# A change to a kernel

A Trainium2 kernel in raw Bass. Each change is traced through the code before it is run; then its result is given, and at the end why.

## The inputs

From the reference program:

~~~python
D_MODEL = 1024
BATCH = 1
SEQ = 1024
DEPTH = 1
DEC_BATCH = 1
DEC_SEQ = 64
PAST_LEN = 512
CHUNK = 64
Q_BLOCK = 128
N_MEM = 256
EPS = 1e-6
BRANCH_W = D_MODEL // 2
N_BRANCH = 3
SB_HEADS = 8
SB_DIM = BRANCH_W // SB_HEADS
SB_W = SB_HEADS * SB_DIM
GLA_HEADS = 4
GLA_DK = 64
GLA_DV = BRANCH_W // GLA_HEADS
GLA_K = GLA_HEADS * GLA_DK
GLA_V = GLA_HEADS * GLA_DV
GLA_RANK = 16
GLA_TAU = 16.0
MEM_HEADS = 4
MEM_DIM = BRANCH_W // MEM_HEADS
MEM_W = MEM_HEADS * MEM_DIM
SPLITS = (SB_W, SB_W, SB_W, GLA_K, GLA_K, GLA_V, GLA_RANK, GLA_V, MEM_W, N_BRANCH * D_MODEL)
IN_W = SB_W * 3 + GLA_K * 2 + GLA_V * 2 + GLA_RANK + MEM_W + N_BRANCH * D_MODEL
N_GROUPS = 4
EXPERTS_PER_GROUP = 8
N_EXPERTS = N_GROUPS * EXPERTS_PER_GROUP
TOP_K = 2
D_EXPERT = D_MODEL // 2
MOE_BLOCK = 128
kernel_name = 'hybrid_stream_sb_gla_hmoe_step'
~~~

The reference program's inputs, by name, type and shape:

~~~text
x_prompt: float32 [1, 1024, 1024]
x_sample: float32 [1, 64, 1024]
mem_prompt: float32 [1, 256, 1024]
cache_sb_k: float32 [1, 1, 512, 8, 64]
cache_sb_v: float32 [1, 1, 512, 8, 64]
state_gla: float32 [1, 1, 4, 64, 128]
cache_mem_k: float32 [1, 1, 256, 4, 128]
cache_mem_v: float32 [1, 1, 256, 4, 128]
norm_mix: float32 [1, 1024]
w_in: float32 [1, 1024, 6672]
w_gla_a2: float32 [1, 16, 256]
b_gla_a: float32 [1, 256]
gla_norm: float32 [1, 512]
norm_mem: float32 [1, 1024]
w_mem_kv: float32 [1, 1024, 1024]
w_branch: float32 [1, 3, 512, 1024]
w_out: float32 [1, 1024, 1024]
norm_ffn: float32 [1, 1024]
w_coarse: float32 [1, 1024, 4]
b_coarse: float32 [1, 4]
w_fine: float32 [1, 4, 1024, 8]
b_fine: float32 [1, 4, 8]
w_e_gate: float32 [1, 32, 1024, 512]
w_e_up: float32 [1, 32, 1024, 512]
w_e_down: float32 [1, 32, 512, 1024]
norm_final: float32 [1024]
~~~

## The kernel

This version passes the check below. Parts that the changes do not touch are left out, as marked.

~~~python
from contextlib import ExitStack
import concourse.bass as bass
from concourse import mybir
F32 = mybir.dt.float32
F32R = mybir.dt.float32r
I32 = mybir.dt.int32
U32 = mybir.dt.uint32
ACT = mybir.ActivationFunctionType
ALU = mybir.AluOpType
AX = mybir.AxisListType
P = 128
D = 1024
KC = D // P
SEQ, DEC = 1024, 64
T = SEQ + DEC
NT = 9
FULL = SEQ // P
GROUPS = [(0, 384), (384, 384), (768, 320)]
WIDE = [(0, 512), (512, 512), (1024, 64)]
PAST, NMEM, CH = 512, 256, 64
EPS = 1e-6
# ... lines 22 to 27 left out
NG, EPG, NE = 4, 8, 32
DE = 512
MAIN = 128
OVER = (2 * T) // (MAIN + 1)
SLOTS = (NE + OVER) * P
def rows_of(t):
    return P if t < FULL else DEC
class Stage(ExitStack):
# ... lines 36 to 39 left out
    def semaphore(self, name):
# ... lines 41 to 45 left out
class Stream:
    def __init__(self, nc, ctx, name, groups, wst, whi, wlo):
# ... lines 48 to 51 left out
        s = lambda n: ctx.semaphore(f"{name}_{n}")
        self.loaded = [s(f"loaded{i}") for i in range(3)]
        self.high, self.low = s("high"), s("low")
        self.product, self.drained, self.passed = s("product"), s("drained"), s("passed")
    def end(self, j):
        return sum(self.groups[:j + 1])
    def load(self, sp, it, j, src):
        sp.wait_ge(self.low, self.nb * it + j + 1)
        sp.sem_inc(self.passed, 1)
        sp.dma_start(self.wst[j % 3][:, :, :], src).then_inc(self.loaded[j % 3], 16)
    def split_high(self, act, it, j):
        act.wait_ge(self.loaded[j % 3], 16 * (self.nb // 3 * it + j // 3 + 1))
        before = self.end(j - 3) + self.per if j >= 3 else self.end(j + self.nb - 3)
# ... lines 65 to 70 left out
    def project(self, pe, it, j, xhi, xlo, groups, banks, only=None):
        pe.wait_ge(self.low, self.nb * it + j + 4)
        for g, (c0, n) in enumerate(groups):
# ... lines 74 to 76 left out
            three_pass(self.nc, banks[g][:, 0:n], [
                (self.whi[j % 3][:, k, :], self.wlo[j % 3][:, k, :], xhi[:, k, c0:c0 + n], xlo[:, k, c0:c0 + n])
                for k in range(KC)]).then_inc(self.product, 1)
    def drain(self, act, it, j, g):
        act.wait_ge(self.product, self.per * (it + 1) + self.end(j - 1) + g + 1)
def three_pass(nc, out, parts):
    for i, (wh, wl, xh, xl) in enumerate(parts):
        nc.tensor.matmul(out, wl, xh, start=(i == 0), stop=False)
        nc.tensor.matmul(out, wh, xl, start=False, stop=False)
        last = nc.tensor.matmul(out, wh, xh, start=False, stop=(i == len(parts) - 1))
    return last
def build(nc, io, stop_after=99):
    top = ExitStack()
    xp = io["x_prompt"].rearrange("b t d -> (b t) d")
# ... lines 91 to 97 stand in the diff
    uid = [0]
    def at(name, shape, dt, off):
        uid[0] += 1
        return nc.alloc_sbuf_tensor_at(f"{name}_{uid[0]}", shape, dt, offset=BASE + off)
    BASE = 16512
    psum = [top.enter_context(nc.psum_tensor(f"bank{i}", [P, 512], F32)) for i in range(8)]
    PA, PB, TB, Z0, Z1, A0, A1, OB = psum
    TW = T * 4
    XH, XL = 0, KC * TW
    OS = 2 * KC * TW
    OG, OM = OS + 4 * TW, OS + 8 * TW
    RING = OS + 12 * TW
    CON = RING + 9 * 4096
# ... lines 111 to 120 left out
    ident = at("ident", [P, P], F32, CON)
# ... lines 122 to 124 left out
    stat = at("stat", [P, 64], F32, CON + 2048)
# ... lines 126 to 128 left out
    def sems(ctx, prefix, names):
        return [ctx.semaphore(f"{prefix}_{n}") for n in names.split()]
    def norm_block(tag, tiles, gain, hi, lo, off, first):
        with Stage(nc) as ctx:
            xt = [at("xt", [P, D], F32, off + 4096 * i) for i in range(2)]
            xn = [at("xn", [P, D], F32, off + 8192 + 4096 * i) for i in range(2)]
            sq = at("sq", [P, D], F32, off + 16384)
            gb = at("gb", [P, D], F32, off + 20480)
            *loaded, gain_in, const, squared, inverted, rooted, normed, turned, high, low = sems(
# ... lines 138 to 152 left out
            def _(sp):
                sp.dma_start(gb[:, :], gain.partition_broadcast(P)).then_inc(gain_in, 16)
                def body(n, turn, u, rows, tile):
                    sp.wait_ge(normed, n + 1)
                    src = tile[0] if tile else xp[bass.ds(n * P, P), :]
                    sp.dma_start(xt[u][0:rows, :], src).then_inc(loaded[u], 16)
# ... lines 159 to 174 left out
            def _(act):
                def body(n, turn, u, rows, tile):
                    act.wait_ge(loaded[u], turn * 16 + 16)
                    act.wait_ge(normed, n + 2)
                    nc.scalar.activation(sq[0:rows, :], xt[u][0:rows, :], ACT.Square,
                                         scale=D ** -0.5, accum_out=stat[0:rows, 0:1]).then_inc(squared, 1)
                    act.wait_ge(inverted, n + 1)
                    nc.scalar.activation(stat[0:rows, 2:3], stat[0:rows, 1:2], ACT.Sqrt).then_inc(rooted, 1)
                    for q in range(2):
                        b = banks[2 * u + q]
                        act.wait_ge(turned, 2 * n + q + 1)
                        c0 = n * P if first else tile[2]
                        dst = hi[:, 4 * q:4 * q + 4, bass.ds(c0, rows)]
# ... lines 188 to 191 left out
            def _(ve):
# ... lines 193 to 195 left out
                def body(n, turn, u, rows, tile):
# ... lines 197 to 199 left out
                    nc.vector.reciprocal(stat[0:rows, 1:2], stat[0:rows, 1:2]).then_inc(inverted, 1)
                    ve.wait_ge(rooted, n + 1)
                    nc.vector.scalar_tensor_tensor(out=xn[u][0:rows, :], in0=xt[u][0:rows, :],
                                                   scalar=stat[0:rows, 2:3], in1=gb[0:rows, :],
                                                   op0=ALU.mult, op1=ALU.mult).then_inc(normed, 1)
# ... lines 205 to 215 left out
            def _(pe):
                pe.wait_ge(const, 1)
                def body(n, turn, u, rows, tile):
                    pe.wait_ge(normed, n + 3)
                    for q in range(2):
# ... lines 221 to 225 left out
                        last.then_inc(turned, 1)
# ... lines 227 to 246 left out
    for half in (1, 0):
# ... lines 248 to 254 left out
    with Stage(nc) as ctx:
        st = Stream(nc, ctx, "b", [3, 3, 3], wst, whi, wlo)
        turned, copied, stored, scored, logged, split, masked, summed, subbed, weighed, cut, used, added, \
            out_read, passed = sems(ctx, "sb", "turned copied stored scored logged split masked summed subbed "
# ... lines 259 to 266 left out
        def _(sp):
            sp.sem_inc(stored, 64)
            for j, c0 in enumerate((C_SQ, C_SK, C_SV)):
                st.load(sp, 0, j, w_in_k[:, :, c0:c0 + P])
            with sp.Fori(0, 4) as hp:
# ... lines 272 to 274 left out
                for q, (nat, dst, dsts) in enumerate(((kn, kout, kouts), (vn, vout, vouts))):
                    sp.wait_ge(copied, 6 * hp + 3 * q + 4)
                    sp.dma_start(dst[:, :, bass.ds(hp * P, P)], nat[:, 0:FULL, :]).then_inc(stored, 16)
# ... lines 278 to 281 left out
        def _(pe):
            pe.sem_inc(st.product, st.per)
            pe.sem_inc(used, 2)
            with pe.Fori(0, 4) as hp:
# ... lines 286 to 298 left out
                for i in range(NS + 5):
                    if i < NS:
                        half, j, u, lo = steps[i]
# ... lines 302 to 305 left out
                    if 3 <= i < NS + 3:
                        a = i - 3
                        half, j, u, lo = steps[a]
# ... lines 309 to 322 left out
                    if i >= 5:
                        a = i - 5
                        half, j, u, lo = steps[a]
# ... lines 326 to 337 left out
        def _(act):
# ... lines 339 to 343 left out
            def drain(hp, j, dst, scale):
                for g, (c0, n) in enumerate(GROUPS):
                    st.drain(act, hp, j, g)
                    nc.scalar.activation(dst[:, c0:c0 + n], pbanks[g][:, 0:n], ACT.Copy,
                                         scale=scale).then_inc(st.drained, 1)
            with act.Fori(0, 4) as hp:
# ... lines 350 to 355 left out
                for i in range(NS + 4):
                    if i < NS:
                        half, j, u, lo = steps[i]
# ... lines 359 to 365 left out
                    if i >= 4:
                        a = i - 4
                        half, j, u, lo = steps[a]
# ... lines 369 to 375 left out
        def _(ve):
# ... lines 377 to 383 left out
            with ve.Fori(0, 4) as hp:
# ... lines 385 to 401 left out
                for i in range(NS + 5):
                    if 2 <= i < NS + 2:
                        a = i - 2
                        half, j, u, lo = steps[a]
# ... lines 406 to 414 left out
                    if 3 <= i < NS + 3:
                        a = i - 3
                        half, j, u, lo = steps[a]
# ... lines 418 to 420 left out
                    if i >= 5 and steps[i - 5][1] == 0 and steps[i - 5][2] == 1:
                        half = steps[i - 5][0]
# ... lines 423 to 427 left out
        def _(pool):
            pool.sem_inc(added, 4)
            with pool.Fori(0, 4) as hp:
                for i in range(2, NS + 4):
                    if i < NS + 2 and diag[i - 2]:
                        a = i - 2
                        half, j, u, lo = steps[a]
# ... lines 435 to 437 left out
                    if 3 <= i < NS + 3:
                        a = i - 3
                        half, j, u, lo = steps[a]
# ... lines 441 to 448 left out
                    if i >= 4 and diag[i - 4]:
                        a = i - 4
                        half, j, u, lo = steps[a]
# ... lines 452 to 457 left out
    NB = PAST // P + 1
# ... lines 459 to 599 left out
    o2 = R3 + 5 * TW
# ... lines 601 to 613 left out
    with Stage(nc) as ctx:
        st = Stream(nc, ctx, "g", [3] * 6, wst, whi, wlo)
        consts, small, ranked, w2_ready, shifted, ln_done, scanned, grown, decayed, shrunk, fell, qd_ready, ke_ready, \
            kd_ready, turned, copied, updated, states, paired, kept, outed, squared, moved, summed, rooted, gated, \
            done, stored, passed, st_in0, st_in1 = sems(
# ... lines 619 to 737 left out
        def _(act):
            nc.scalar.preload_act_table_set("natural_log_exp_and_others")
            act.sem_inc(st.drained, 2)
            def drain(p, j, dst, scale=1.0):
                for g, (c0, n) in enumerate(GROUPS):
                    st.drain(act, p, j, g)
                    nc.scalar.activation(dst[:, c0:c0 + n], pb2(j)[g][:, 0:n], ACT.Copy,
                                         scale=scale).then_inc(st.drained, 1)
            with act.Fori(0, 2) as p:
# ... lines 747 to 767 left out
                for u in range(2):
# ... lines 769 to 780 left out
                    for g, (c0, n) in enumerate(WIDE):
                        nc.scalar.activation(osq[:, c0:c0 + n], [Z0, Z1, TB][g][:, 0:n], ACT.Ln,
                                             scale=1.0 / P, bias=stat[:, 10:11])
# ... lines 784 to 786 left out
        def _(ve):
# ... lines 788 to 794 left out
            with ve.Fori(0, 2) as p:
# ... lines 796 to 833 left out
                for u in range(2):
# ... lines 835 to 838 left out
                    for c in range(NCH):
# ... lines 840 to 842 left out
                        src, dst = (c, c + 1) if c < 16 else (17, 18)
# ... lines 844 to 885 left out
    with Stage(nc) as ctx:
        st = Stream(nc, ctx, "mm", [3, 1, 1], wst, whi, wlo)
        cache_in, turned, copied, scored, peaked, expd, scaled, outed, out_read, stored, passed = sems(
# ... lines 889 to 923 left out
        def _(pe):
# ... lines 925 to 928 left out
            def body(h, project, split):
# ... lines 930 to 948 left out
                def weigh(g):
                    c0, n = WIDE[g]
                    pe.wait_ge(copied, 7 * h + [5, 7, 8][g])
                    src = mn if g < 2 else cm
# ... lines 953 to 991 left out
        def _(act):
            act.sem_inc(st.drained, 2)
            act.sem_inc(out_read, 1)
            def drain(h, j, g):
                dst, scale = ((mqT, P ** -0.5), (mkT, 1.0), (mvT, 1.0))[j]
                c0, n = GROUPS[g] if j == 0 else (0, NMEM)
                st.drain(act, h, j, g)
                nc.scalar.activation(dst[:, c0:c0 + n], mbanks[j][g][:, 0:n], ACT.Copy, scale=scale).then_inc(st.drained, 1)
# ... lines 1000 to 1005 left out
            def body(h, project, split):
                between = {1: ((0, 0), (0, 1)), 2: ((0, 2),), 3: ((1, 0),), 4: ((2, 0),)}
                for q in range(5):
                    act.wait_ge(peaked, 5 * h + q + 1)
                    act.wait_ge(copied, 7 * h + 2 + q)
                    for i, t in enumerate(pairs[q]):
                        r = rows_of(t)
                        last = nc.scalar.activation(pt[q % 2][0:r, i, :], QB[q][0:r, i * NMEM:(i + 1) * NMEM], ACT.Exp,
                                                    bias=nbias[0:r, 2 * q + i:2 * q + i + 1],
                                                    accum_out=stat[0:r, 2 * q + i:2 * q + i + 1])
# ... lines 1016 to 1026 left out
        def _(ve):
            ve.sem_inc(st.low, 3)
            ve.sem_inc(copied, 1)
            ve.sem_inc(stored, 32)
# ... lines 1031 to 1033 left out
            def body(h, project, split):
# ... lines 1035 to 1040 left out
                def scale(a):
                    r, k = (P, 2) if a < 4 else (DEC, 1)
                    ve.wait_ge(expd, 5 * h + a + 1)
                    nc.vector.reciprocal(stat[0:r, 16 + 2 * a:16 + 2 * a + k], stat[0:r, 2 * a:2 * a + k])
                    ve.drain()
                    for i in range(k):
                        last = nc.vector.tensor_scalar(pt[a % 2][0:r, i, :], pt[a % 2][0:r, i, :],
                                                       stat[0:r, 16 + 2 * a + i:17 + 2 * a + i], None, ALU.mult)
                    last.then_inc(scaled, 1)
                def turn(q):
                    ve.wait_ge(turned, 7 * h + 3 + q)
                    n = 2 * P if q < 4 else DEC
                    src = TB[:, :].rearrange("p (m c) -> p m c", m=2)[:, :, 0:n]
                    nc.vector.tensor_copy(pT[:, :, 2 * q * P:2 * q * P + n], src).then_inc(copied, 1)
                for q in range(4):
                    peak(q)
                ve.wait_ge(turned, 7 * h + 1)
                nc.vector.tensor_copy(cmT[:, :], TB[:, 0:NMEM]).then_inc(copied, 1)
                scale(0)
                ve.wait_ge(stored, 32 * h + 32)
                ve.wait_ge(turned, 7 * h + 2)
                nc.vector.tensor_copy(mn[:, :, :].rearrange("p a b -> p (a b)"), TB[:, :]).then_inc(copied, 1)
# ... lines 1063 to 1072 left out
    mixT = at("mixT", [P, KC, T], F32, R2)
# ... lines 1074 to 1079 left out
    with Stage(nc) as ctx:
        st = Stream(nc, ctx, "e", [3, 3, 3], wst, whi, wlo)
        w0, w1_, w2_, branched, weighed, passed, cleared = sems(ctx, "mx", "w0 w1 w2 branched weighed passed cleared")
# ... lines 1083 to 1088 left out
        def _(sp):
            with sp.Fori(0, KC) as d:
                for n in range(3):
                    st.load(sp, d, n, w_in_k[:, :, bass.ds(C_GT + n * D + d * P, P)])
                    sp.wait_ge(branched, 9 * d + 3 * n + 3)
                    sp.sem_inc(passed, 1)
                    sp.dma_start(wb[n][:, :, :], wbr[n, :, :, bass.ds(d * P, P)]).then_inc(wsem[n], 16)
        @block.gpsimd
        def _(pool):
            nc.gpsimd.memset(nil[:, :], 0.0)
            pool.drain()
            with pool.Fori(0, OVER) as b:
                dst = ysd[bass.ds(b * P + NE * P, P), :].rearrange("p (a c) -> p a c", c=256)
                pool.dma_start(dst, nil[:, :].unsqueeze(1).to_broadcast([P, D // 256, 256])).then_inc(cleared, 16)
            pool.wait_ge(cleared, 16 * OVER)
# ... lines 1104 to 1131 left out
        def _(ve):
# ... lines 1133 to 1136 left out
            with ve.Fori(0, KC) as d:
                for n in range(3):
                    for g, (c0, m) in enumerate(GROUPS):
# ... lines 1140 to 1142 left out
                        if n == 0:
                            nc.vector.tensor_tensor(mixT[:, d, c0:c0 + m], sg[g][:, 0:m], b, ALU.mult).then_inc(weighed, 1)
                        else:
                            nc.vector.tensor_tensor(tm[(3 * n + g) % 2][:, 0:m], sg[g][:, 0:m], b, ALU.mult).then_inc(weighed, 1)
                            ve.drain()
                            nc.vector.tensor_tensor(mixT[:, d, c0:c0 + m], mixT[:, d, c0:c0 + m],
                                                    tm[(3 * n + g) % 2][:, 0:m], ALU.add)
                    with ve.If(d < KC - 1):
# ... lines 1151 to 1153 left out
    wdd = io["w_e_down"][0, :, :, :].rearrange("e (p k) n -> e p k n", p=P)
    wo_s = at("wo_s", [P, KC, D], F32, 0)
    wo_h = at("wo_h", [P, KC, D], F32R, 32768)
    wo_l = at("wo_l", [P, KC, D], F32R, 65536)
    f = 98304
# ... lines 1159 to 1165 stand in the diff
    wr = at("wr", [P, KC, NG + NE], F32, f + 49152)
    f = f + 49152 + 1152
    br = at("br", [P, NG + NE], F32, f)
    lgc = at("lgc", [P, 8], F32, f + 160)
    lgf = at("lgf", [P, NE], F32, f + 192)
    top8 = at("top8", [P, 16], F32, f + 320)
    idx8 = at("idx8", [P, 16], U32, f + 384)
    idf = at("idf", [P, 8], F32, f + 448)
# ... lines 1174 to 1180 left out
    oh = at("oh", [P, 2, NT, NE], F32, f)
    rank = at("rank", [P, NT, NE], F32, f + 2304)
# ... lines 1183 to 1200 left out
    sq = at("sq", [P, D], F32, f)
    slot = at("slot", [P, NT, NE], F32, f + 4096)
# ... lines 1203 to 1210 left out
    wts = at("wts", [P, NT, 2], F32, K0)
    sidx = [at("sidx", [P, NT], I32, K0 + 96 + 64 * k) for k in range(2)]
# ... lines 1213 to 1215 left out
    with Stage(nc) as ctx:
        w_in_s, gains, split_h, split_l, x0, x1, mhigh, mlow, hdone, sq_done, inverted, rooted, ndone, mixed, turned, ncopied, \
            logged, early, argued, expd, picked, ranked, taken, stored, consts, filled, scat, counted, found, ready, saved = sems(
# ... lines 1219 to 1241 left out
        def _(sp):
# ... lines 1243 to 1248 left out
            sp.dma_start(gb[:, :], io["norm_ffn"][0, :].partition_broadcast(P)).then_inc(gains, 16)
            sp.dma_start(br[:, 0:NG], io["b_coarse"][0, :].partition_broadcast(P)).then_inc(gains, 16)
            sp.dma_start(br[:, NG:NG + NE], io["b_fine"][0, :, :].rearrange("g e -> (g e)").partition_broadcast(P)).then_inc(gains, 16)
            def body(n, turn, u, rows):
                sp.wait_ge(hdone, n + 1)
                sp.sem_inc(ready, 1)
                src = xs[:, :] if isinstance(n, int) else xp[bass.ds(n * P, P), :]
                sp.dma_start(xt[u][0:rows, :], src).then_inc(xsem[u], 16)
            each(sp, body)
            sp.wait_ge(split_l, KC)
# ... lines 1259 to 1262 left out
        def _(pool):
            nc.gpsimd.iota(ioti[:, :], [[1, NE]], base=0, channel_multiplier=0)
            nc.gpsimd.iota(thri[:, :], [[1, OVER]], base=0, channel_multiplier=0)
            nc.gpsimd.iota(tok[:, :], [[P, NT]], base=0, channel_multiplier=1)
            nc.gpsimd.memset(zfill[:, :], 0)
            nc.gpsimd.memset(oh[:, :, :, :], 0.0)
            nc.gpsimd.memset(rank[:, FULL, :], 0.0)
            nc.gpsimd.memset(ohs[:, :], 0.0)
            nc.gpsimd.memset(zero32[:, :], 0.0)
            nc.gpsimd.memset(lgc[:, :], -3e38)
            pool.drain()
            pool.sem_inc(consts, 1)
            pool.dma_start(slot_tok.rearrange("(p a) one -> p (a one)", p=P), zfill[:, :]).then_inc(filled, 16)
            pool.wait_ge(filled, 16)
# ... lines 1277 to 1285 stand in the diff
            pool.wait_ge(found, 1)
            for k in range(2):
                for t in range(NT):
                    r = rows_of(t)
                    pool.indirect_dma_start(slot_tok, bass.IndirectOffsetOnAxis(ap=sidx[k][0:r, t:t + 1], axis=0),
                                            tok[0:r, t:t + 1], None).then_inc(scat, 16)
            pool.wait_ge(scat, 16 * 2 * NT)
        @block.tensor
        def _(pe):
            pe.sem_inc(mixed, 2)
            pe.wait_ge(consts, 1)
            pe.wait_ge(split_l, KC)
# ... lines 1298 to 1307 left out
            def route(n, turn, u, rows):
                pe.wait_ge(ndone, n + 1)
                for q in range(2):
# ... lines 1311 to 1315 left out
                    last.then_inc(turned, 1)
# ... lines 1317 to 1322 left out
            def count(n, turn, u, rows):
                pe.wait_ge(picked, n + 1)
                pe.wait_ge(taken, n + 1)
                nc.tensor.matmul(TB[0:rows, 0:NE], above[0:rows, 0:rows], oht[0:rows, :], start=True, stop=False)
                nc.tensor.matmul(TB[0:rows, 0:NE], ones[:, 0:rows], ohs[:, :], start=False, stop=True).then_inc(ranked, 1)
            skewed(pe, (0, project), (1, route), (2, count))
            pe.wait_ge(taken, NT + 1)
            nc.tensor.matmul(TB[:, 0:NE], ones[:, :], ohs[:, :], start=True, stop=True).then_inc(counted, 1)
        @block.scalar
        def _(act):
            act.wait_ge(w_in_s, 16)
            for k in range(KC):
                nc.scalar.activation(wo_h[:, k, :], wo_s[:, k, :], ACT.Copy).then_inc(split_h, 1)
            def high(n, turn, u, rows):
                act.wait_ge(mixed, n + 1)
# ... lines 1338 to 1344 stand in the diff
            def copy(n, turn, u, rows):
                for q in range(2):
                    act.wait_ge(turned, 2 * n + q + 1)
                    nc.scalar.activation(nT[:, 4 * q:4 * q + 4, 0:rows],
                                         [A0, A1][q][:, :].rearrange("p (k t) -> p k t", k=4)[:, :, 0:rows],
                                         ACT.Copy).then_inc(ncopied, 1)
            def exps(n, turn, u, rows):
                act.wait_ge(argued, n + 2)
                nc.scalar.activation(sc[0:rows, 4:8], lgc[0:rows, 0:4], ACT.Exp, bias=sc[0:rows, 0:1],
                                     accum_out=sc[0:rows, 1:2])
                nc.scalar.activation(stat[0:rows, 4:5], stat[0:rows, 3:4], ACT.Exp).then_inc(expd, 1)
# ... lines 1356 to 1358 left out
        def _(ve):
# ... lines 1360 to 1370 left out
            def low(n, turn, u, rows):
                ve.wait_ge(mhigh, n + 1)
                nc.vector.tensor_tensor(tile_l[u][:, :, 0:rows], mixT[:, :, bass.ds(n * P, rows)],
                                        tile_h[u][:, :, 0:rows].bitcast(F32), ALU.subtract).then_inc(mlow, 1)
            def residual(n, turn, u, rows):
                R = slice(0, rows)
                ve.wait_ge(xsem[u], turn * 16 + 16)
                ve.wait_ge(saved, n + 1)
# ... lines 1379 to 1392 stand in the diff
                ve.wait_ge(logged, n + 1)
                nc.vector.tensor_tensor(lgc[R, 0:NG], OB[R, 0:NG], br[R, 0:NG], ALU.add)
                nc.vector.tensor_tensor(lgf[R, :], OB[R, NG:NG + NE], br[R, NG:], ALU.add)
                ve.drain()
                nc.vector.max(top8[R, 0:8], lgc[R, :])
                ve.drain()
                nc.vector.max_index(idx8[R, 0:8], top8[R, 0:8], lgc[R, :])
                nc.vector.tensor_scalar(sc[R, 0:1], top8[R, 0:1], -1.0, None, ALU.mult)
                ve.drain()
                nc.vector.tensor_copy(idf[R, 0:1], idx8[R, 0:1])
                ve.drain()
                nc.vector.tensor_scalar(oh4[R, :], iot[R, 0:NG], idf[R, 0:1], None, ALU.is_equal)
                ve.drain()
                nc.vector.tensor_tensor(gsel[R, :, :], lgf[R, :].rearrange("p (g e) -> p g e", g=NG),
                                        oh4[R, :].unsqueeze(2).to_broadcast([rows, NG, EPG]), ALU.mult)
# ... lines 1408 to 1425 left out
                nc.vector.tensor_tensor(oht[R, :], oh[R, 0, n, :], oh[R, 1, n, :], ALU.add).then_inc(picked, 1)
# ... lines 1427 to 1435 left out
            def take(n, turn, u, rows):
                R = slice(0, rows)
                ve.wait_ge(ranked, n + 1)
                nc.vector.tensor_copy(rank[R, n, :], TB[R, 0:NE])
                nc.vector.tensor_tensor(ohs[R, :], ohs[R, :], oht[R, :], ALU.add).then_inc(taken, 1)
# ... lines 1441 to 1476 left out
            for k in range(2):
                nc.vector.tensor_tensor(prod[:, :, :], slot[:, :, :], oh[:, k, :, :], ALU.mult)
                ve.drain()
                nc.vector.tensor_reduce(sflt[k][:, :], prod[:, :, :], AX.X, ALU.add)
                ve.drain()
                nc.vector.tensor_copy(sidx[k][:, :], sflt[k][:, :])
                ve.drain()
            ve.sem_inc(found, 1)
    e0 = 98304
    xe = [at("xe", [P, D], F32, e0 + 4096 * i) for i in range(2)]
    xeT = [at("xeT", [P, KC, P], F32, e0 + 8192 + 4096 * i) for i in range(2)]
    gl = [at("gl", [P, DE], F32, e0 + 16384 + 2048 * i) for i in range(2)]
    hT = [at("hT", [P, 4, P], F32, e0 + 20480 + 2048 * i) for i in range(2)]
# ... lines 1490 to 1498 stand in the diff
        def further(eng, body):
            many = eng.value_load(ovi[0:1, OVER:OVER + 1], min_val=0, max_val=OVER)
            with eng.Fori(0, OVER // 2) as i:
                for u in range(2):
                    with eng.If(many > i * 2 + u):
                        e = None
                        if eng.engine == nc.sync.engine:
                            e = eng.value_load(ovi[0:1, bass.ds(i * 2 + u, 1)], min_val=0, max_val=NE - 1)
# ... lines 1507 to 1518 left out
                step(i * 2 + 2, i + 1, 0)
            step(NE - 1, NE // 2 - 1, 1)
            tail(NE - 1, NE // 2 - 1, 1)
        prev = lambda n, turn, u: (n - 1, turn - 1 + u, 1 - u)
# ... lines 1523 to 1530 stand in the diff
                    sp.sem_inc(uin_[0], 16)
                else:
                    sp.wait_ge(hidden, 2 * n + 1)
                    sp.sem_inc(passed, 1)
                    sp.dma_start(wg[u][:, :, :], wgd[bass.ds(e, 1), :, :, :].rearrange("e p k n -> (e p) k n")).then_inc(gin_[u], 16)
                    sp.wait_ge(hidden, 2 * n + 2)
                    sp.sem_inc(passed, 1)
                    sp.dma_start(wu[u][:, :, :], wud[bass.ds(e, 1), :, :, :].rearrange("e p k n -> (e p) k n")).then_inc(uin_[u], 16)
                sp.wait_ge(downed, n + 1)
                sp.sem_inc(passed, 1)
                sp.dma_start(wd[u][:, :, :], wdd[bass.ds(e, 1), :, :, :].rearrange("e p k n -> (e p) k n")).then_inc(din_[u], 16)
# ... lines 1542 to 1548 stand in the diff
                pool.drain()
                pool.indirect_dma_start(xe[u][:, :], None, htd,
                                        bass.IndirectOffsetOnAxis(ap=tcur[u][:, :], axis=0)).then_inc(fetched[u], 16)
            each(pool, body)
        @block.tensor
# ... lines 1554 to 1559 stand in the diff
                    pe.wait_ge(copied, 2 * n + q + 3)
                    for k in range(4):
                        kk = 4 * q + k
                        last = nc.tensor.transpose([A0, A1][q][:, k * P:(k + 1) * P],
                                                   xe[u][:, :].rearrange("p (c k) -> p k c", k=KC)[:, kk, :], ident[:, :])
                    last.then_inc(turned, 1)
            def up(n, turn, u, bank, w, came):
                pe.wait_ge(came[u], 16 * turn + 16)
                pe.wait_ge(copied, 2 * n + 6)
                pe.wait_ge(multiplied, n + 1)
                for k in range(KC):
                    last = nc.tensor.matmul(bank[:, :], xeT[u][:, k, :], w[u][:, k, :],
                                            start=(k == 0), stop=(k == KC - 1))
                last.then_inc(hidden, 1)
            def turn_h(n, turn, u):
                pe.wait_ge(multiplied, n + 2)
                pe.wait_ge(hcopied, n + 1)
# ... lines 1577 to 1579 left out
                last.then_inc(hturned, 1)
            def down(n, turn, u):
                pe.wait_ge(din_[u], 16 * turn + 16)
                pe.wait_ge(hcopied, n + 2)
                pe.wait_ge(read, n + 1)
# ... lines 1585 to 1588 left out
                last.then_inc(downed, 1)
# ... lines 1590 to 1618 left out
        def _(act):
            act.sem_inc(read, 1)
            act.sem_inc(s0, 16)
            act.sem_inc(s1, 16)
            def silu(n, turn, u):
                act.wait_ge(hidden, 2 * n + 5)
                nc.scalar.activation(gl[u][:, :], PA[:, :], ACT.Silu).then_inc(silued, 1)
            def out(n, turn, u):
                act.wait_ge(stored[u], 16 * turn + 16)
                act.wait_ge(downed, n + 3)
                for half in range(2):
                    last = nc.scalar.activation(ye[u][:, half * 512:half * 512 + 512], [Z0, Z1][half][:, :], ACT.Copy)
                last.then_inc(read, 1)
                act.wait_ge(read, n + 2)
                act.sem_inc(passed, 1)
                act.dma_start(ysd[bass.ds(n * P, P), :], ye[u][:, :]).then_inc(stored[u], 16)
# ... lines 1635 to 1642 left out
            many = act.value_load(ovi[0:1, OVER:OVER + 1], min_val=0, max_val=OVER)
            act.wait_ge(s0, 16 + 16 * (NE // 2))
            act.wait_ge(s1, 16 + 16 * (NE // 2))
            with act.Fori(0, OVER // 2) as i:
                for u in range(2):
                    with act.If(many > i * 2 + u):
                        act.wait_ge(stored[u], 16 * (NE // 2 + i) + 32)
# ... lines 1650 to 1655 stand in the diff
            def copy_x(n, turn, u):
                for q in range(2):
                    ve.wait_ge(turned, 2 * n + q + 1)
                    nc.vector.tensor_copy(xeT[u][:, 4 * q:4 * q + 4, :].rearrange("p a b -> p (a b)"),
                                          [A0, A1][q][:, :]).then_inc(copied, 1)
            def multiply(n, turn, u):
                ve.wait_ge(hidden, 2 * n + 6)
# ... lines 1663 to 1669 stand in the diff
                multiply(*b)
                copy_x(*succ(*b))
            def step(*b, more=True):
                copy_h(*prev(*b))
                multiply(*b)
# ... lines 1675 to 1679 left out
                step(i * 2 + 2, i + 1, 0)
            step(NE - 1, NE // 2 - 1, 1, more=False)
            copy_h(NE - 1, NE // 2 - 1, 1)
            def body(n, turn, u, e):
                copy_x(n, turn, u)
# ... lines 1685 to 1756 stand in the diff
_INS = ["x_prompt", "x_sample", "mem_prompt", "cache_sb_k", "cache_sb_v", "state_gla", "cache_mem_k", "cache_mem_v",
        "norm_mix", "w_in", "w_gla_a2", "b_gla_a", "gla_norm", "norm_mem", "w_mem_kv", "w_branch", "w_out",
        "norm_ffn", "w_coarse", "b_coarse", "w_fine", "b_fine", "w_e_gate", "w_e_up", "w_e_down", "norm_final"]
def kernel(**inputs):
    import numpy as _np
# ... lines 1762 to 1766 left out
    for name in _INS:
        a = _np.ascontiguousarray(inputs[name])
        arrays[f"in_{name}_dram"] = a
        io[name] = nc.dram_tensor(f"in_{name}_dram", a.shape, _mybir.dt.from_np(a.dtype), kind="ExternalInput").ap()
# ... lines 1771 to 1775 left out
~~~

## The check

Each version is built for the chip and then run in the instruction-level simulator with its race detector on. The run must end, and the outputs must be finite and agree with the reference within bounds. A version can fail by a data race, a semaphore race, a deadlock, NaN or inf, wrong values, a read of memory that it has not written, or a refusal by the build. The simulator fills memory that was never written with NaN and refuses most reads of bytes that still belong to an earlier tile.

## Change 1, to the kernel above

~~~diff
--- before.py
+++ after.py
@@ -91,7 +91,6 @@
     xs = io["x_sample"].rearrange("b t d -> (b t) d")
     w_in = io["w_in"][0, :, :]
     w_in_k = w_in.rearrange("(k p) n -> p k n", p=P)
-    hbuf = nc.dram_tensor("h_rows", (T, D), F32).ap()
     htd = nc.dram_tensor("ffn_rows", (T, D), F32).ap()
     ysd = nc.dram_tensor("expert_rows", (SLOTS, D), F32).ap()
     slot_tok = nc.dram_tensor("slot_token", (SLOTS, 1), I32).ap()
@@ -1159,7 +1158,9 @@
     tile_h = [at("tile_h", [P, KC, P], F32R, f + 4096 * i) for i in range(2)]
     tile_l = [at("tile_l", [P, KC, P], F32R, f + 8192 + 4096 * i) for i in range(2)]
     xt = [at("xt", [P, D], F32, f + 16384 + 4096 * i) for i in range(2)]
-    hrow = [at("hrow", [P, D], F32, f + 24576 + 4096 * i) for i in range(2)]
+    hlast = at("hlast", [P, KC, P], F32, f + 24576)
+    hrow = lambda n, rows: (hlast[0:rows, :, :] if isinstance(n, int) and n == FULL else mixT[0:rows, :, bass.ds(n * P, P)])
+    wide = lambda ap: ap.rearrange("p (k c) -> p k c", c=P)
     nrow = [at("nrow", [P, D], F32, f + 32768 + 4096 * i) for i in range(2)]
     nT = at("nT", [P, KC, P], F32, f + 40960)
     gb = at("gb", [P, D], F32, f + 45056)
@@ -1277,9 +1278,8 @@
             def body(n, turn, u, rows):
                 pool.wait_ge(ndone, n + 1)
                 pool.sem_inc(ready, 1)
-                pool.dma_start(hbuf[bass.ds(n * P, rows), :], hrow[u][0:rows, :]).then_inc(stored, 16)
                 pool.dma_start(htd[bass.ds(n * P, rows), :], nrow[u][0:rows, :]).then_inc(stored, 16)
-                pool.wait_ge(stored, 32 * n + 32)
+                pool.wait_ge(stored, 16 * n + 16)
                 pool.sem_inc(saved, 1)
             pool.sem_inc(saved, 2)
             each(pool, body)
@@ -1338,7 +1338,8 @@
                 nc.scalar.activation(tile_h[u][:, :, 0:rows], mixT[:, :, bass.ds(n * P, rows)], ACT.Copy).then_inc(mhigh, 1)
             def norm(n, turn, u, rows):
                 act.wait_ge(hdone, n + 3)
-                nc.scalar.activation(sq[0:rows, :], hrow[u][0:rows, :], ACT.Square,
+                act.sem_inc(ready, 1)
+                nc.scalar.activation(wide(sq[0:rows, :]), hrow(n, rows), ACT.Square,
                                      scale=D ** -0.5, accum_out=stat[0:rows, 0:1]).then_inc(sq_done, 1)
                 act.wait_ge(inverted, n + 1)
                 nc.scalar.activation(stat[0:rows, 2:3], stat[0:rows, 1:2], ACT.Sqrt).then_inc(rooted, 1)
@@ -1379,14 +1380,15 @@
                 ve.wait_ge(mixed, n + 3)
                 for half in range(2):
                     c = slice(half * 512, half * 512 + 512)
-                    last = nc.vector.tensor_tensor(hrow[u][R, c], xt[u][R, c], [[Z0, Z1], [PA, PB]][u][half][R, :], ALU.add)
+                    last = nc.vector.tensor_tensor(hrow(n, rows)[:, 4 * half:4 * half + 4, :], wide(xt[u][R, c]),
+                                                   wide([[Z0, Z1], [PA, PB]][u][half][R, :]), ALU.add)
                 last.then_inc(hdone, 1)
                 ve.wait_ge(sq_done, n + 1)
                 nc.vector.tensor_scalar(stat[R, 1:2], stat[R, 0:1], EPS, None, ALU.add)
                 ve.drain()
                 nc.vector.reciprocal(stat[R, 1:2], stat[R, 1:2]).then_inc(inverted, 1)
                 ve.wait_ge(rooted, n + 1)
-                nc.vector.scalar_tensor_tensor(out=nrow[u][R, :], in0=hrow[u][R, :], scalar=stat[R, 2:3], in1=gb[R, :],
+                nc.vector.scalar_tensor_tensor(out=wide(nrow[u][R, :]), in0=hrow(n, rows), scalar=stat[R, 2:3], in1=wide(gb[R, :]),
                                                op0=ALU.mult, op1=ALU.mult).then_inc(ndone, 1)
             def choose(n, turn, u, rows):
                 R = slice(0, rows)
@@ -1490,9 +1492,12 @@
     ye = [at("ye", [P, D], F32, e0 + 24576 + 4096 * i) for i in range(2)]
     toks = at("toks", [P, NE + OVER], I32, e0 + 32768)
     tcur = [at("tcur", [P, 1], I32, e0 + 33792 + 32 * i) for i in range(2)]
+    NB = NE + OVER
+    trows = at("trows", [NB, P], I32, e0 + 34304)
+    tflt = at("tflt", [NB, P], F32, e0 + 34816)
     with Stage(nc) as ctx:
-        toks_in, f0, f1, g0, g1, u0, u1, d0, d1, turned, copied, hidden, silued, multiplied, hturned, hcopied, downed, \
-            read, s0, s1, passed = sems(ctx, "x", "toks_in f0 f1 g0 g1 u0 u1 d0 d1 turned copied hidden silued multiplied "
+        toks_in, named, f0, f1, g0, g1, u0, u1, d0, d1, turned, copied, hidden, silued, multiplied, hturned, hcopied, downed, \
+            read, s0, s1, passed = sems(ctx, "x", "toks_in named f0 f1 g0 g1 u0 u1 d0 d1 turned copied hidden silued multiplied "
                                         "hturned hcopied downed read s0 s1 passed")
         fetched, gin_, uin_, din_, stored = [f0, f1], [g0, g1], [u0, u1], [d0, d1], [s0, s1]
         block = ctx.enter_context(nc.Block())
@@ -1523,8 +1528,7 @@
         succ = lambda n, turn, u: (n + 1, turn + u, 1 - u)
         @block.sync
         def _(sp):
-            with nc.allow_non_contiguous_dma(reason="one word a slot, once"):
-                sp.dma_start(toks[:, :], slot_tok.rearrange("(b p) one -> p (b one)", p=P)).then_inc(toks_in, 16)
+            sp.dma_start(trows[:, :], slot_tok.rearrange("(b p) one -> b (p one)", p=P)).then_inc(toks_in, 16)
             def body(n, turn, u, e):
                 if isinstance(n, int) and n == 0:
                     sp.sem_inc(gin_[0], 16)
@@ -1542,7 +1546,7 @@
             each(sp, body)
         @block.gpsimd
         def _(pool):
-            pool.wait_ge(toks_in, 16)
+            pool.wait_ge(named, 2)
             def body(n, turn, u, e):
                 pool.wait_ge(copied, 2 * n + 2)
                 nc.gpsimd.tensor_copy(tcur[u][:, :], toks[:, bass.ds(n, 1)])
@@ -1554,6 +1558,8 @@
         def _(pe):
             pe.sem_inc(downed, 2)
             pe.sem_inc(hidden, 4)
+            pe.wait_ge(named, 1)
+            nc.tensor.transpose(TB[:, 0:NB], tflt[:, :], ident[0:NB, 0:NB]).then_inc(hturned, 1)
             def turn_x(n, turn, u):
                 pe.wait_ge(fetched[u], 16 * turn + 16)
                 for q in range(2):
@@ -1650,6 +1656,10 @@
                         act.sem_inc(passed, 1)
         @block.vector
         def _(ve):
+            ve.wait_ge(toks_in, 16)
+            nc.vector.tensor_copy(tflt[:, :], trows[:, :]).then_inc(named, 1)
+            ve.wait_ge(hturned, 1)
+            nc.vector.tensor_copy(toks[:, :], TB[:, 0:NB]).then_inc(named, 1)
             ve.sem_inc(copied, 4)
             ve.sem_inc(hcopied, 1)
             ve.sem_inc(multiplied, 1)
@@ -1663,7 +1673,7 @@
                 ve.wait_ge(silued, n + 1)
                 nc.vector.tensor_tensor(gl[u][:, :], gl[u][:, :], PB[:, :], ALU.mult).then_inc(multiplied, 1)
             def copy_h(n, turn, u):
-                ve.wait_ge(hturned, n + 1)
+                ve.wait_ge(hturned, n + 2)
                 nc.vector.tensor_copy(hT[u][:, :, :].rearrange("p a b -> p (a b)"), TB[:, :]).then_inc(hcopied, 1)
             def head(*b):
                 copy_x(*b)
@@ -1685,72 +1695,72 @@
                 multiply(n, turn, u)
                 copy_h(n, turn, u)
             further(ve, body)
-    ya = [at("ya", [P, D], F32, 4096 * i) for i in range(2)]
-    yb = [at("yb", [P, D], F32, 8192 + 4096 * i) for i in range(2)]
-    hh = [at("hh", [P, D], F32, 16384 + 4096 * i) for i in range(2)]
-    gf = at("gf", [P, D], F32, 24576)
-    junk = at("junk", [P, D], F32, 28672)
+    ya = [at("ya", [P, D], F32, 8192 * i) for i in range(NT)]
+    yb = [at("yb", [P, D], F32, 8192 * i + 4096) for i in range(NT)]
+    f = 8192 * NT
+    yo = [at("yo", [P, D], F32, f + 4096 * i) for i in range(3)]
+    gf = at("gf", [P, D], F32, f + 12288)
+    junk = at("junk", [P, D], F32, f + 16384)
     with Stage(nc) as ctx:
-        g_in, h0, h1, y0, y1, summed, sq_done, inverted, rooted, finished, o0, o1 = sems(
-            ctx, "z", "g_in h0 h1 y0 y1 summed sq_done inverted rooted finished o0 o1")
-        hs_, ys_, os_ = [h0, h1], [y0, y1], [o0, o1]
+        g_in, summed, sq_done, inverted, rooted, finished, o0, o1, o2_, *ys_ = sems(
+            ctx, "z", "g_in summed sq_done inverted rooted finished o0 o1 o2 " + " ".join(f"y{t}" for t in range(NT)))
+        os_ = [o0, o1, o2_]
         block = ctx.enter_context(nc.Block())
         yp = io["out0"].rearrange("b t d -> (b t) d")
         ysm = io["out1"].rearrange("b t d -> (b t) d")
         @block.sync
         def _(sp):
             sp.dma_start(gf[:, :], io["norm_final"].partition_broadcast(P)).then_inc(g_in, 16)
-            for t in range(NT + 1):
-                if t < NT:
-                    r, u = rows_of(t), t % 2
-                    if t >= 2:
-                        sp.wait_ge(os_[u], 16 * (t // 2))
-                    sp.dma_start(hh[u][0:r, :], hbuf[t * P:t * P + r, :]).then_inc(hs_[u], 16)
-                if t >= 1:
-                    a = t - 1
-                    r = rows_of(a)
-                    sp.wait_ge(finished, a + 1)
-                    sp.dma_start(yp[a * P:a * P + r, :] if a < FULL else ysm[:, :],
-                                 hh[a % 2][0:r, :]).then_inc(os_[a % 2], 16)
-            sp.wait_ge(o0, 16 * 5)
-            sp.wait_ge(o1, 16 * 4)
+            for t in range(NT):
+                r = rows_of(t)
+                sp.wait_ge(finished, t + 1)
+                sp.dma_start(yp[t * P:t * P + r, :] if t < FULL else ysm[:, :],
+                             yo[t % 3][0:r, :]).then_inc(os_[t % 3], 16)
+            for i in range(3):
+                sp.wait_ge(os_[i], 16 * (NT // 3))
         @block.gpsimd
         def _(pool):
             for t in range(NT):
-                r, u = rows_of(t), t % 2
-                if t >= 2:
-                    pool.wait_ge(summed, t - 1)
+                r = rows_of(t)
                 for k, dst in enumerate((ya, yb)):
-                    pool.indirect_dma_start(dst[u][0:r, :], None, ysd,
-                                            bass.IndirectOffsetOnAxis(ap=sidx[k][0:r, t:t + 1], axis=0)).then_inc(ys_[u], 16)
+                    pool.indirect_dma_start(dst[t][0:r, :], None, ysd,
+                                            bass.IndirectOffsetOnAxis(ap=sidx[k][0:r, t:t + 1], axis=0)).then_inc(ys_[t], 16)
         @block.scalar
         def _(act):
             for t in range(NT):
-                r, u = rows_of(t), t % 2
+                r = rows_of(t)
                 act.wait_ge(summed, t + 1)
-                nc.scalar.activation(junk[0:r, :], hh[u][0:r, :], ACT.Square, scale=D ** -0.5,
-                                     accum_out=stat[0:r, 0:1]).then_inc(sq_done, 1)
+                nc.scalar.activation(junk[0:r, :], ya[t][0:r, :], ACT.Square, scale=D ** -0.5,
+                                     accum_out=stat[0:r, t:t + 1]).then_inc(sq_done, 1)
                 act.wait_ge(inverted, t + 1)
-                nc.scalar.activation(stat[0:r, 2:3], stat[0:r, 1:2], ACT.Sqrt).then_inc(rooted, 1)
+                nc.scalar.activation(stat[0:r, 32 + t:33 + t], stat[0:r, 16 + t:17 + t], ACT.Sqrt).then_inc(rooted, 1)
         @block.vector
         def _(ve):
+            def add(t):
+                r = rows_of(t)
+                ve.wait_ge(ys_[t], 32)
+                nc.vector.scalar_tensor_tensor(out=wide(ya[t][0:r, :]), in0=wide(ya[t][0:r, :]), scalar=wts[0:r, t, 0:1],
+                                               in1=hrow(t, r), op0=ALU.mult, op1=ALU.add)
+                ve.drain()
+                nc.vector.scalar_tensor_tensor(out=ya[t][0:r, :], in0=yb[t][0:r, :], scalar=wts[0:r, t, 1:2],
+                                               in1=ya[t][0:r, :], op0=ALU.mult, op1=ALU.add).then_inc(summed, 1)
+            def scale(t):
+                r = rows_of(t)
+                ve.wait_ge(sq_done, t + 1)
+                nc.vector.tensor_scalar(stat[0:r, 16 + t:17 + t], stat[0:r, t:t + 1], EPS, None, ALU.add)
+                ve.drain()
+                nc.vector.reciprocal(stat[0:r, 16 + t:17 + t], stat[0:r, 16 + t:17 + t]).then_inc(inverted, 1)
+                ve.wait_ge(rooted, t + 1)
+                if t >= 3:
+                    ve.wait_ge(os_[t % 3], 16 * (t // 3))
+                nc.vector.scalar_tensor_tensor(out=yo[t % 3][0:r, :], in0=ya[t][0:r, :], scalar=stat[0:r, 32 + t:33 + t],
+                                               in1=gf[0:r, :], op0=ALU.mult, op1=ALU.mult).then_inc(finished, 1)
             ve.wait_ge(g_in, 16)
-            for t in range(NT):
-                r, u = rows_of(t), t % 2
-                ve.wait_ge(hs_[u], 16 * (t // 2 + 1))
-                ve.wait_ge(ys_[u], 32 * (t // 2 + 1))
-                for k, src in enumerate((ya, yb)):
-                    last = nc.vector.scalar_tensor_tensor(out=hh[u][0:r, :], in0=src[u][0:r, :], scalar=wts[0:r, t, k:k + 1],
-                                                          in1=hh[u][0:r, :], op0=ALU.mult, op1=ALU.add)
-                    ve.drain()
-                ve.sem_inc(summed, 1)
-                ve.wait_ge(sq_done, t + 1)
-                nc.vector.tensor_scalar(stat[0:r, 1:2], stat[0:r, 0:1], EPS, None, ALU.add)
-                ve.drain()
-                nc.vector.reciprocal(stat[0:r, 1:2], stat[0:r, 1:2]).then_inc(inverted, 1)
-                ve.wait_ge(rooted, t + 1)
-                nc.vector.scalar_tensor_tensor(out=hh[u][0:r, :], in0=hh[u][0:r, :], scalar=stat[0:r, 2:3],
-                                               in1=gf[0:r, :], op0=ALU.mult, op1=ALU.mult).then_inc(finished, 1)
+            for t in range(NT + 1):
+                if t < NT:
+                    add(t)
+                if t >= 1:
+                    scale(t - 1)
     top.close()
 _OUTS = [(1, 1024, 1024), (1, 64, 1024), (1, 1, 1024, 8, 64), (1, 1, 1024, 8, 64), (1, 1, 4, 64, 128),
          (1, 1, 256, 4, 128), (1, 1, 256, 4, 128), (1, 1, 64, 8, 64), (1, 1, 64, 8, 64), (1, 1, 4, 64, 128)]
~~~

### Trace

1. The hunks in order.
- DRAM: `hbuf` goes.
- Mix stage layout: `hrow[2]` becomes `hlast` (4096 bytes at f + 24576) plus a lambda that returns `hlast` for integer n == FULL, and otherwise columns n*P of `mixT`. `wide` splits 1024 columns as 8 x 128.
- Pool: one store per tile, and the wait becomes 16n+16.
- Scalar norm: reads `hrow(n, rows)`, with an added `sem_inc(ready, 1)`.
- Vector residual: writes h through the lambda and scales from it.
- Expert layout: adds `NB`, `trows`, `tflt` and the semaphore `named`.
- Sync: loads `trows` in place of `toks`.
- Pool: waits on `named` >= 2.
- PE: transposes `tflt` into TB and increments `hturned`.
- Vector: two copies, and `copy_h` waits for n+2.
- Final stage: nine `ya`/`yb` pairs, three `yo`, one gather semaphore per tile, h taken from `hrow(t, r)`.

2. Does anything still read `hbuf`? Its one writer (pool) and its one printed reader (the final sync loop) are both removed, along with the `hs_` waits. With one store per tile, `stored` reaches 16 after tile 0, 80 after tile 4 and 144 after tile 8, and `pool.wait_ge(stored, 16 * n + 16)` asks for exactly those values. Each wait stands before the next store, so no two of these DMAs share the count.

3. Can h for tile n overwrite `mixT` columns that are still needed? `high` on Scalar and `low` on Vector read columns n*P and produce `tile_h` and `tile_l`. Residual n waits on `mixed` >= n+3, and PE pre-increments it by 2, so the projection of tile n is over. The printed projection data come from tiles that `mhigh` and `mlow` signal. Other tiles use other columns. For n=0, columns 0..127 are written; for n=4, 512..639; for n=7, 896..1023. T is 1088, so tile 8 has only 64 columns left for 8x128 values per row, hence `hlast`. The shapes agree: `hrow(n, rows)[:, 4*half:4*half+4, :]` is rows x 4 x 128, and both `wide` operands are rows x 4 x 128. One input is in SBUF and one in PSUM, which the Trainium skill's PSUM page permits for VectorE.

4. Reader order in the mix stage: Scalar waits `hdone` >= n+3. The pre-increment of `hdone` is in left-out lines, but the threshold is the old one. Vector reads h back after `sq_done`, which Scalar raises after reading h under the `hdone` wait. The added `ready` increment meets no printed wait.

5. Token list. OVER = 2176 // 129 = 16, so NB = 48. `trows` is [48,128], 512 bytes at e0+34304, ending at 34816 where `tflt` begins; that one ends at 35328. `tcur` ends below 33860, so none of these overlap. Sync loads `trows`, and Vector waits `toks_in` >= 16 and converts. PE waits `named` >= 1 and transposes [48,128] against ident[0:48,0:48] into TB[:, 0:48]. Vector waits `hturned` >= 1, copies to int32 and raises `named` to 2. Pool waits for 2 before reading `toks`. Token numbers lie below 2^24, so fp32 carries them exactly.

6. Does the extra `hturned` increment disturb TB? Before `turn_h` for n=0, PE waits `multiplied` >= 2. One increment is Vector's start increment, and the second comes from the multiply, which follows the `toks` copy on Vector's FIFO queue and also depends on Pool's `named` >= 2 through the fetched rows. So the TB read is over by then. `copy_h` for n=0 waits 2, n=15 waits 17, n=31 waits 33: one above the old count each time, matching the one added increment. No cycle appears: sync to Vector to PE to Vector to Pool, and the PE transpose stands ahead of its first fetch wait.

7. Lifetime. Formerly h crossed the expert stage in DRAM; now it must stay in SBUF. Is every byte of it left alone? `mixT` was live beside the whole routing region, whose layout reaches at least 98304 + 49152 + 1152 = 148608. The printed expert tiles end at 98304 + 35328 = 133632, so these do not reach `mixT`. R2 and the weight tiles are in left-out lines; nothing printed contradicts this.

8. The same question for `hlast`. Printed: `f = 98304` immediately before the hunk, then `hlast = at("hlast", [P, KC, P], F32, f + 24576)`, which is offset 122880 to 126976. In the expert stage `e0 = 98304` and `ye = [at("ye", [P, D], F32, e0 + 24576 + 4096 * i) for i in range(2)]`, so `ye[0]` is 122880 to 126976. These are the same bytes exactly. Both go through `at`, which adds the same BASE, so no shift separates them.

9. Is `ye[0]` written? Scalar's `out(n, turn, u)` copies Z0 and Z1 into `ye[u][:, ...]`, all 128 partitions, for every main block. The 32 main blocks alternate u: n=0 writes `ye[0]`, n=16 does, n=30 does, with overflow blocks of u=0 possibly after. So `hlast` is lost already at n=0, on every schedule. Nothing stores or restores it in between, since the `hbuf` store is gone.

10. Who reads it later? In the final stage `add(8)` has t as the integer 8 == FULL and r = 64, so `in1=hrow(t, r)` is hlast[0:64]. It then adds rows of the last u=0 expert block in place of x + projection for the 64 sample tokens. These are finite expert outputs, since unused slots fetch token 0 by `zfill`. The square, the norm and `out1` all follow from that sum.

11. Does this surface as something other than wrong numbers? The bytes were written, so no NaN fill is met. Scalar's write and Vector's later read lie in different blocks, and `ye` is also stored and waited on before the stage ends, so a race is not the evident form. The addresses are fixed by hand, and this kernel re-uses offsets between stages throughout; a refusal over ownership is possible but less likely.

12. The rest of the final stage. `ya` and `yb` fill 0 to 73728, `yo` ends at 86016, `gf` at 90112, `junk` at 94208, below `hlast`. Each `ys_[t]` receives two gathers, 32, and the wait is for the full 32. `yo[t % 3]` for t=3 waits 16, t=8 waits 32, and the closing waits are 48, three stores each. Each tile has its own `stat` columns: t, 16+t, 32+t, at most 40 of 64. `add(t)` ahead of `scale(t-1)` still lets Scalar advance: `summed` for t comes without needing `inverted`. The drain stands between the two updates of `ya[t]`.

13. Weighing: orderings, counts and shapes of the new token path close. The one certain fault is the address coincidence of `hlast` with `ye[0]`. Tiles 0 to 7 would come out right from `mixT`, while the 64 sample rows should lose their residual and differ far beyond rounding. The forecast is finite but wrong values in the sample output, with an ownership refusal on that read as the remote alternative.

Verdict before the run: it gives wrong values (chance of passing: 4 in 100).

### Result

The version read memory that it had not written, or went out of bounds.

~~~text
RuntimeError: Attempt to read data for sbuf tensor hlast_115_5888 (id: 120) accessed memory that's potentially conflicting with
  - ye_173_7468 (line 100, 
~~~

## Trying a fix

Step 8 names it: `hlast_115` and `ye_173`, the one conflicting tile shown before the message is cut, share 122880 to 126976. `ye` has to leave those bytes; e0 + 36864 onward held only `nrow[1]` and `nT`, both dead once routing ends.

~~~diff
--- before.py
+++ after.py
@@ -1490,5 +1490,5 @@
     gl = [at("gl", [P, DE], F32, e0 + 16384 + 2048 * i) for i in range(2)]
     hT = [at("hT", [P, 4, P], F32, e0 + 20480 + 2048 * i) for i in range(2)]
-    ye = [at("ye", [P, D], F32, e0 + 24576 + 4096 * i) for i in range(2)]
+    ye = [at("ye", [P, D], F32, e0 + 36864 + 4096 * i) for i in range(2)]
     toks = at("toks", [P, NE + OVER], I32, e0 + 32768)
     tcur = [at("tcur", [P, 1], I32, e0 + 33792 + 32 * i) for i in range(2)]
~~~

`ye` now fills 135168 to 143360, above `tflt`'s end at 133632 and below 148608, inside bytes that routing used beside `mixT`. The other printed expert tiles and the final stage's tiles, which end at 94208, miss `hlast`. The risk is a left-out tile still live in the new range, such as `ovi` or a weight tile, or a later fault in the last tile's sums. Neither looks likely, so a pass is expected. Chance of passing: 88 in 100.

The patched version passed the check.

The check passes with `ye` at 135168 to 143360, so `hlast` now lasts until the final stage and the sample rows keep their residual; the patched version was not run on a chip. The patch cures the fault, adds no wait and gives up no part of the change. That the new bytes held "only" `nrow[1]` and `nT` is true of the printed tiles up to 143360, where `gb` begins; left-out ones were guessed at. Moving `hlast` past 133632 instead would also need a free place in the routing layout.

## Why change 1 failed

The rule is inferred from the check's statement and the message, which names a read of `hlast` in conflict with `ye`: once a later tensor has taken and written bytes, most reads of them under the old name are refused. The overlap itself comes from the code. Before the change h crossed the expert stage in DRAM, in `hbuf`, so `hrow` could be dead by then and its bytes free for `ye`.

On a chip (not run) nothing would refuse the read; the 64 sample rows would add finite expert outputs as their residual, so `out1` would be wrong.

The trace in hindsight. Steps 8 to 10 found the cause, with the right bytes. Step 11 chose the wrong outcome: "a refusal over ownership is possible but less likely". It assumed that offsets re-used by hand between stages escape the checker. The check's statement that the simulator "refuses most reads of bytes that still belong to an earlier tile" pointed towards a refusal. Re-use in the passing kernel does not show that an old name may be read after a new tensor has written its bytes. The message names a read of `hlast`, and the only printed read of it after `ye` is written is in `add(8)`; the run stopped at such a read, before any output was compared, and step 13 should have ranked the refusal above wrong values.

Step 7 measured only `mixT` against the expert tiles, although its own end figure, 133632, already lies above the start of `hlast`; step 8 supplied the comparison. The patched version passes with `ye` moved alone, which supports the rest of the trace as it stands, though no run tested each hunk by itself.

To carry over. When a change keeps in SBUF, across a stage, a value that formerly sat in DRAM, compare its byte range with every tile of the stages it now crosses. In this simulator an overlapping write by the later tensor, followed by a read under the old name, is for most reads a refusal rather than wrong values.
